# Mixer block: convolution, gated recurrence, memory attention, then product-key expert lookup

A Trainium2 kernel in raw Bass, and a series of changes to it. Each change is traced through the code, then its result is given.

`plan()` produces one list of steps, and TensorE, ScalarE and VectorE each walk it in their own instruction stream, acting on the steps that concern them. The sync queue loads the inputs and streams weight blocks through the four slots of `W`; TensorE multiplies into two alternating banks per ring, `bankA` and `bankB`, while ScalarE and VectorE work on the results. `A_full` and `B_full` count the filled pieces, and `A_free` and `B_free` count the released ones. Further semaphores such as `sq_done`, `root`, `h_done` and `m_done` order individual hand-overs between engines. In the retrieval part GpSimd gathers rows into the six slots of `ring`, VectorE forms dot products with them, and TensorE accumulates the weighted rows in `wide`.

## The inputs

The reference program's inputs, by name, type and shape:

~~~text
x: float32 [1, 512, 1024]
mem: float32 [1, 256, 1024]
norm_mix_g: float32 [1, 1024]
w_in: float32 [1, 1024, 7680]
hg_lb: float32 [2, 2, 512]
hg_norm_g: float32 [1, 512]
sc_conv_w: float32 [1, 3, 512]
mem_norm_g: float32 [1, 1024]
w_mem_kv: float32 [1, 1024, 1024]
w_branch: float32 [1, 3, 512, 1024]
w_out: float32 [1, 1024, 1024]
norm_ffn_g: float32 [1, 1024]
peer_w_q: float32 [1, 1024, 2048]
peer_sub_keys: float32 [1, 8, 2, 128, 128]
peer_u: float32 [1, 16384, 1024]
peer_v: float32 [1, 16384, 1024]
final_norm_g: float32 [1024]
~~~

## The kernel

This version passes the check below. Parts that the changes do not touch are left out, as marked.

~~~python
from contextlib import ExitStack
import numpy as np
import concourse.bass as bass
from concourse import mybir
F32 = mybir.dt.float32
U32 = mybir.dt.uint32
BF16 = mybir.dt.bfloat16
ALU = mybir.AluOpType
ACT = mybir.ActivationFunctionType
AX_X = mybir.AxisListType.X
P = 128
T = 512
D = 1024
KD = D // P
NT = T // P
HALF = 256
TPH = HALF // P
HALVES = T // HALF
NMEM = 256
H = 4
CH = 64
NCH = T // CH
BW = 512
BC = BW // P
EPS = 1e-6
NEG = -3.0e38
HP = 16
PH = 8
NK = 128
TOP = 16
SLOTS = PH * TOP
RING = 6
GROUP = 2
QH = 4
HQ = PH // QH
SHARE = {"best": 5.0, "look": 4.0, "conv": 2.6, "mq": 2.6, "branch": 3.8, "logits": 2.0, "values": 2.0, "hg": 4.0,
         "wout": 2.6, "ffn": 2.0, "turn": 1.5, "query": 2.6, "keys": 1.0}
FIRST_END = (24, 48, 72)
MORE_END = (24, 48, 72)
WSLOTS = 4
WCOLS = 256
CAND_ROWS = ((0, 1, 16), (1, 1, 8), (2, 1, 5), (3, 1, 4), (4, 4, 3), (8, 8, 1))
NCAND = sum(ni * nj for _, ni, nj in CAND_ROWS)
COL_Q, COL_V, COL_F, COL_B, COL_HG, COL_SB, COL_SC, COL_SH, COL_MQ, COL_GATE = (BW * i for i in range(10))
C_ID, C_ONE, C_IOTA = 0, 128, 256
C_N = C_IOTA + NCAND
S_MF, S_MB, S_KEEP = 0, 128, 256
S_N = S_KEEP + T
V_MIX, V_MEM, V_LB, V_HG, V_CONV = 0, 8, 16, 32, 36
V_N = 48
BRANCH_ORDER = (1, 2, 0)
def constants():
    c, m = np.zeros((P, C_N), np.float32), np.zeros((P, S_N), np.float32)
    c[:, C_ID:C_ID + P] = np.eye(P)
    c[:, C_ONE:C_ONE + P] = 1.0
    s, t = np.arange(P)[:, None], np.arange(P)[None, :]
    same = s // CH == t // CH
    m[:, S_MF:S_MF + P] = same & (s <= t)
    m[:, S_MB:S_MB + P] = same & (s >= t)
    m[:, S_KEEP:S_KEEP + T] = np.arange(T) % CH != 0
    c[:, C_IOTA:] = np.arange(NCAND)
    return c, m
def plan():
    steps = [("norm_mem",), ("norm_in",)]
    steps += [("kv", b) for b in range(4)]
    steps += [("z", d, b) for d in range(2) for b in range(2)]
    steps += [("q", b) for b in range(2)] + [("v", b) for b in range(2)]
    def mixers(f):
        conv = [("conv", f, ch // 2, ch % 2, w) for ch in range(BC) for w in "ChB"]
        mq = [("mq", f, h // 2, h % 2) for h in range(H)]
        att = [(k, f, *h) for h in range(H) for k, h in (("logits", (h,)), ("hg", (h // 2, h % 2)), ("values", (h,)))]
        br = {n: [("branch", f, n, b, c) for b in range(4) for c in range(2)] for n in range(3)}
        return conv, mq, att, br
    def tail(f):
        return [("wout", f, b, t) for b in range(4) for t in range(TPH)] + [("ffn", f)], \
            [("turn", f, t) for t in range(TPH)]
    def scores(f, g):
        return [s for b in (2 * g, 2 * g + 1) for s in (("query", f, b, 0), ("query", f, b, 1), ("keys", f, b))]
    def topk(t, g):
        return [("best", t, g), ("look", t, g)]
# ... lines 81 to 92 left out
    def mixed(main, other, every):
        out, other = [], list(other)
        for i, s in enumerate(main):
            out.append(s)
            if (i + 1) % every == 0 and other:
                out.append(other.pop(0))
        return out + other
# ... lines 100 to 124 left out
    def spread(todo, until):
        start, done, whole = slot, 0.0, sum(SHARE[s[0]] for s in todo)
        for s in todo:
            done += SHARE[s[0]]
            n = round(done / whole * (until - start)) + start - slot
            gather(min(n - n % 2, 4))
            steps.append(s)
# ... lines 132 to 147 left out
def tensor_order(steps):
    steps = list(steps)
    for i in range(len(steps) - 1):
        a, b = steps[i:i + 2]
        if a[0] == "gather" and a[3] <= RING and chunks_of(b):
            steps[i:i + 2] = b, a
    return steps
def chunks_of(step):
    k = step[0]
    if k in ("norm_in", "norm_mem"):
        return [("A", step)]
    if k == "kv":
        return [("A", (*step, c)) for c in range(2)]
    if k in ("z", "q"):
        return [("A", (*step, c)) for c in range(2)]
    if k == "v":
        return [("A", (*step, t)) for t in range(NT)]
    if k == "conv":
        return [("A" if step[4] == "C" else "B", step)]
    if k in ("mq", "query"):
        return [("A", step)]
    if k == "branch":
        return [("A", (*step, "gate")), ("B", (*step, "br"))]
    if k == "hg":
        return [("A", (*step, "z")), ("A", (*step, "ss"))]
    if k == "wout":
        return [("B", step)]
    if k in ("turn", "keys"):
        return [("A", (*step, g)) for g in range(2)]
    return []
# ... lines 178 to 201 left out
def build(nc, a, out):
# ... lines 203 to 220 left out
    with ExitStack() as ctx:
        def sb(name, shape, dt=F32):
            return ctx.enter_context(nc.sbuf_tensor(name, shape, dt))
        def sem(name):
            return ctx.enter_context(nc.semaphore(name))
# ... lines 226 to 234 left out
        W = sb("W", [P, WSLOTS, KD * WCOLS])
# ... lines 236 to 246 left out
        WIN = HALF + 1
# ... lines 248 to 257 left out
        AR = RING * 2 * D + NT * D + TPH * D + 3 * HP * TOP + 2 * PH * NCAND + 3 * SLOTS + TOP * NCAND + 2 * NT * SLOTS
        arena = sb("arena", [P, AR])
        at = [0]
        def cut(n):
            at[0] += n
            assert at[0] <= AR, at[0]
            return arena[:, at[0] - n:at[0]]
# ... lines 265 to 273 left out
        PT = [cut(NT * P) for _ in range(2)]
        state = [cut(NCH * P).rearrange("p (n e) -> p n e", n=NCH) for _ in range(2)]
        decay = [cut(NCH) for _ in range(2)]
        hcst = cut(S_N)
        at[0] = 0
        ring = cut(RING * 2 * D).rearrange("p (s n) -> p s n", s=RING)
# ... lines 280 to 282 left out
        ti = cut(HP * TOP).bitcast(U32).rearrange("p (s k) -> p s k", s=HP)
        cs, ci = (cut(PH * NCAND).rearrange("p (h c) -> p h c", h=PH) for _ in range(2))
        bs, posf = (cut(SLOTS).rearrange("p (h k) -> p h k", h=PH) for _ in range(2))
        pos = cut(SLOTS).bitcast(U32).rearrange("p (h k) -> p h k", h=PH)
        eq = cut(TOP * NCAND).rearrange("p (k c) -> p k c", k=TOP)
        gate = cut(NT * SLOTS).rearrange("p (t s) -> p t s", t=NT)
        idx = cut(NT * SLOTS).bitcast(U32).rearrange("p (t s) -> p t s", t=NT)
        banks = [ctx.enter_context(nc.psum_tensor(f"bank{i}", [P, 512], F32)) for i in range(6)]
        wide = ctx.enter_context(nc.psum_tensor("wide", [P, 1024], F32))
        bankA, bankB = banks[0:2], banks[2:4]
        tp, scb = banks[4], banks[5]
        x_in, c_in, mem_in, late_in = sem("x_in"), sem("c_in"), sem("mem_in"), sem("late_in")
        w_in = [sem(f"w_in{i}") for i in range(WSLOTS)]
        A_full, A_free = sem("A_full"), sem("A_free")
        B_full, B_free = sem("B_full"), sem("B_free")
        v_ord, a_ord = sem("v_ord"), sem("a_ord")
        sq_done, root, eps_done, lb_exp = sem("sq_done"), sem("root"), sem("eps_done"), sem("lb_exp")
        h_done, m_done = sem("h_done"), sem("m_done")
        lb_done = sem("lb_done")
        zero_done = sem("zero_done")
        logf_done = sem("logf_done")
        dsub, exps, prods = sem("dsub"), sem("exps"), sem("prods")
        kd_turned, kd_copied = sem("kd_turned"), sem("kd_copied")
        sc_made, sc_masked = sem("sc_made"), sem("sc_masked")
        ds_made, st_done = sem("ds_made"), sem("st_done")
        o_made, o_kept = sem("o_made"), sem("o_kept")
        y1_done = sem("y1_done")
        lg_made, mx_done, pexp, pnorm = sem("lg_made"), sem("mx_done"), sem("pexp"), sem("pnorm")
        p_turned, pT_done, pv_made, y2_done = sem("p_turned"), sem("pT_done"), sem("pv_made"), sem("y2_done")
        osq_done, y0_done = sem("osq_done"), sem("y0_done")
        x_nat, opened = sem("x_nat"), sem("opened")
        ssq_done, h2_done = sem("ssq_done"), sem("h2_done")
        gd_done, ge_done, idx_done, gate_done = sem("gd_done"), sem("ge_done"), sem("idx_done"), sem("gate_done")
        landed = [sem(f"landed{i}") for i in range(RING)]
        staged, seen = sem("staged"), sem("seen")
        dot, gel, wgt, dia, used = sem("dot"), sem("gel"), sem("wgt"), sem("dia"), sem("used")
        drained, fsq, fdone, out_done = sem("drained"), sem("fsq"), sem("fdone"), sem("out_done")
        top1_done, lb_diff = sem("top1_done"), sem("lb_diff")
        last_before_hg = {}
        for f in range(HALVES):
            before = steps[:steps.index(("hg", f, 0, 0))]
            last_before_hg[f] = [key for s in before for r, key in chunks_of(s) if r == "B"][-1]
        full = {"A": A_full, "B": B_full}
        free = {"A": A_free, "B": B_free}
        def n_of(r, key):
            return place[r][key] + 1
        def bank_of(r, key):
            return (bankA if r == "A" else bankB)[place[r][key] % 2]
        def wblock(step, i):
            b = block_of[step, i]
            kc = blocks[b][2] // P
            return W[:, b % WSLOTS, 0:kc * WCOLS].rearrange("p (k n) -> p k n", k=kc)
        def window(f):
            return (0, 0 + HALF + 1, 1) if f == 0 else (HALF - 1, HALF + 1, 0)
        src = {"in": a["w_in"], "kv": a["w_kv"], "br": a["w_br"], "out": a["w_out"], "pq": a["w_pq"]}
        xn = a["x"].rearrange("(t p) n -> t p n", p=P)
        outn = out.rearrange("b (t p) n -> (b t) p n", p=P)
        def land_count(g):
            return 16 * (g // RING + 1)
        block = ctx.enter_context(nc.Block())
        @block.sync
        def _(sp):
            sp.dma_start(memT, a["memT"].rearrange("(k p) t -> p k t", p=P)).then_inc(mem_in, 16)
            sp.dma_start(cst[:, :], a["cst"]).then_inc(c_in, 16)
            sp.dma_start(vec[:, :], a["vec"]).then_inc(c_in, 16)
            xT_v = a["xT"].rearrange("(k p) t -> p k t", p=P)
            for i in range(4):
                sp.dma_start(hT[:, 2 * i:2 * i + 2, :], xT_v[:, 2 * i:2 * i + 2, :]).then_inc(x_in, 16)
            sp.dma_start(hcst, a["hcst"]).then_inc(c_in, 16)
            xload_at = {block_of[("wout", f, 0, 0), 0]: f for f in range(HALVES)}
            for b, (name, r0, rows, c0, cols) in enumerate(blocks):
                if b >= WSLOTS:
                    r, key = block_end[b - WSLOTS]
                    sp.wait_ge(full[r], n_of(r, key))
                kc = rows // P
                sp.dma_start(W[:, b % WSLOTS, 0:kc * cols].rearrange("p (k n) -> p k n", k=kc),
                             src[name][r0:r0 + rows, c0:c0 + cols].rearrange("(k p) n -> p k n", p=P))\
                  .then_inc(w_in[b % WSLOTS], 16)
                if b == 5:
                    sp.dma_start(keys[:, :], a["keys"]).then_inc(late_in, 16)
                    sp.dma_start(g_ffn[:, :], a["g_ffn"]).then_inc(late_in, 16)
                    sp.dma_start(g_fin[:, :], a["g_fin"]).then_inc(late_in, 16)
                if b in xload_at:
                    f = xload_at[b]
                    if f == 0:
                        sp.wait_ge(o_kept, H)
                    else:
                        sp.wait_ge(opened, TPH * f)
                        sp.wait_ge(h2_done, TPH * f)
                    for t in range(TPH):
                        sp.dma_start(x2[:, t, :], xn[TPH * f + t]).then_inc(x_nat, 16)
            sp.wait_ge(out_done, 16 * NT)
        @block.gpsimd
        def _(pool):
            def issue(t, k, s, it):
                g = t * SLOTS + k
                pool.wait_ge(used, it * RING + (g + 1))
                col = idx[:, t, bass.ds(it * RING + k, 1)] if not isinstance(it, int) else idx[:, t, k:k + 1]
                nc.gpsimd.tensor_copy(stage[:, s, :], col).then_inc(staged, 1)
                pool.wait_ge(staged, it * RING + (g + 1))
                pool.sem_inc(seen, 1)
                pool.indirect_dma_start(ring[:, s, :], None, a["uv"],
                                        bass.IndirectOffsetOnAxis(ap=stage[:, s, :], axis=0)).then_inc(landed[s], 16)
            n = SLOTS // QH
            for t in range(NT):
                for g in range(QH):
                    pool.wait_ge(idx_done, QH * t + g + 1)
                    k = n * g
                    with pool.Fori(0, n // RING) as it:
                        for i in range(RING):
                            issue(t, k + i, (t * SLOTS + k + i) % RING, it)
                    for i in range(n // RING * RING, n):
                        issue(t, k + i, (t * SLOTS + k + i) % RING, 0)
        @block.tensor
        def _(pe):
            mm = nc.tensor.matmul
            def open_piece(r, key):
                n = n_of(r, key)
                if n > 2:
                    pe.wait_ge(free[r], n - 2)
                return bank_of(r, key)
            def need_weights(step, i):
                b = block_of[step, i]
                pe.wait_ge(w_in[b % WSLOTS], 16 * (b // WSLOTS + 1))
                return wblock(step, i)
            def project(r, key, outp, lhs, rhs, kc=KD):
                for k in range(kc):
                    last = mm(outp, lhs(k), rhs(k), start=(k == 0), stop=(k == kc - 1))
                last.then_inc(full[r], 1)
            def products(t, k, s, it):
                g = t * SLOTS + k
                pe.wait_ge(dia, it * RING + (g + 1))
                for c in range(2):
                    last = mm(wide[:, 512 * c:512 * c + 512], diag[:, s, :], ring[:, s, D + 512 * c:D + 512 * c + 512],
                              start=False, stop=False, skip_group_check=True)
                last.then_inc(used, 1)
            for step in tensor_order(steps):
                kind = step[0]
                pieces = chunks_of(step)
                if kind in ("norm_in", "norm_mem"):
                    bank = open_piece(*pieces[0])
                    sq, n, c0 = (sqx, T, KD) if kind == "norm_in" else (sqm, NMEM, 0)
                    pe.wait_ge(c_in, 48)
                    for k in range(KD):
                        pe.wait_ge(sq_done, c0 + k + 1)
                        last = mm(bank[:, 0:n], ones, sq[:, k, :], start=(k == 0), stop=(k == KD - 1))
                    last.then_inc(A_full, 1)
                elif kind == "kv":
                    b = step[1]
                    w = need_weights(step, 0)
                    pe.wait_ge(m_done, KD)
                    for c in range(2):
                        r, key = pieces[c]
                        bank = open_piece(r, key)
                        if b < 2:
                            project(r, key, bank[:, 0:NMEM], lambda k: w[:, k, c * P:c * P + P], lambda k: memT[:, k, :])
                        else:
                            project(r, key, bank[:, 0:WCOLS], lambda k: memT[:, k, c * P:c * P + P], lambda k: w[:, k, :])
                elif kind in ("z", "q"):
                    w = need_weights(step, 0)
                    pe.wait_ge(h_done, KD)
                    for c in range(2):
                        r, key = pieces[c]
                        bank = open_piece(r, key)
                        project(r, key, bank[:, :], lambda k: w[:, k, c * P:c * P + P], lambda k: hT[:, k, :])
                elif kind == "v":
                    w = need_weights(step, 0)
                    for t in range(NT):
                        r, key = pieces[t]
                        bank = open_piece(r, key)
                        project(r, key, bank[:, 0:WCOLS], lambda k: hT[:, k, t * P:t * P + P], lambda k: w[:, k, :])
                elif kind == "conv":
                    _, f, b, c, which = step
# ... lines 456 to 480 left out
                elif kind == "hg":
# ... lines 482 to 490 left out
                    pe.wait_ge(osq_done, f * H + h + 1)
                    mm(bank[:, 0:HALF], ones, tmp[:, c, :], start=True, stop=True).then_inc(A_full, 1)
                elif kind == "intra":
                    _, h, d = step
# ... lines 495 to 516 left out
                elif kind == "o":
# ... lines 518 to 520 left out
                    for j in range(NT):
                        cols = slice(j * P, j * P + P)
                        vj = v[:, j, h * P:h * P + P]
                        mm(tp[:, cols], vj, PT[0][:, cols], start=True, stop=False, skip_group_check=True)
                        last = mm(tp[:, cols], vj, PT[1][:, cols], start=False, stop=False, skip_group_check=True)
                        work = [(d, n) for n in (2 * j, 2 * j + 1) for d in range(2)
                                if not (d == 0 and n == 0) and not (d == 1 and n == NCH - 1)]
                        for d, n in work:
                            cc = slice(n * CH, n * CH + CH)
# ... lines 530 to 532 left out
                elif kind == "logits":
                    _, f, h = step
                    u = H * f + h
                    pe.wait_ge(A_free, n_of("A", ("mq", f, h // 2, h % 2)))
                    if u >= 1:
                        pe.wait_ge(pexp, TPH * u)
                    else:
                        pe.wait_ge(sc_masked, 2 * H)
                    for t in range(TPH):
                        last = mm(scb[:, t * NMEM:(t + 1) * NMEM], mqT[:, h, t * P:t * P + P], mkT[:, h, :],
                                  start=True, stop=True)
                    last.then_inc(lg_made, 1)
                elif kind == "values":
                    _, f, h = step
                    u = H * f + h
                    if u >= 1:
                        pe.wait_ge(y2_done, u)
                    else:
                        pe.wait_ge(o_kept, H)
                    pe.wait_ge(pnorm, u + 1)
                    for m in range(2):
                        for t in range(TPH):
                            last = nc.tensor.transpose(tp[:, m * HALF + t * P:m * HALF + t * P + P],
                                                       prob[:, t, m * P:m * P + P], ident)
                    last.then_inc(p_turned, 1)
                    pe.wait_ge(pT_done, u + 1)
                    for m in range(2):
                        last = mm(tp[:, 0:HALF], mv[:, m, h * P:h * P + P], probT[:, m, :], start=(m == 0), stop=(m == 1))
                    last.then_inc(pv_made, 1)
                elif kind == "wout":
                    _, f, b, t = step
                    w = need_weights(step, 0)
                    pe.wait_ge(B_free, n_of("B", ("branch", f, BRANCH_ORDER[-1], 3, 1, "br")))
                    r, key = pieces[0]
                    bank = open_piece(r, key)
                    project(r, key, bank[:, 0:WCOLS], lambda k: merged[:, k, t * P:t * P + P], lambda k: w[:, k, :])
                elif kind == "turn":
                    _, f, t = step
                    for g, (r, key) in enumerate(pieces):
                        bank = open_piece(r, key)
                        pe.wait_ge(h2_done, TPH * f + t + 1)
                        for k in range(4):
                            last = nc.tensor.transpose(bank[:, k * P:k * P + P],
                                                       h2[:, TPH * f + t, (4 * g + k) * P:(4 * g + k + 1) * P], ident)
                        last.then_inc(A_full, 1)
                elif kind == "query":
                    _, f, b, c = step
                    w = need_weights(step, 0)
                    pe.wait_ge(A_free, n_of("A", ("turn", f, TPH - 1, 1)))
                    r, key = pieces[0]
                    bank = open_piece(r, key)
                    project(r, key, bank[:, 0:HALF], lambda k: w[:, k, c * P:c * P + P], lambda k: merged[:, k, :])
                elif kind == "keys":
                    _, f, b = step
                    pe.wait_ge(late_in, 48)
                    for c, (r, key) in enumerate(pieces):
                        hp = 2 * b + c
                        bank = open_piece(r, key)
                        pe.wait_ge(A_free, n_of("A", ("query", f, b, c)))
                        for t in range(TPH):
                            last = mm(bank[:, t * P:t * P + P], qpT[:, c, t * P:t * P + P], keys[:, hp * NK:hp * NK + NK],
                                      start=True, stop=True)
                        last.then_inc(A_full, 1)
                elif kind == "open":
                    t = step[1]
# ... lines 598 to 600 left out
                    else:
                        pe.wait_ge(drained, t)
                    pe.wait_ge(B_free, n_of("B", ("wout", t // TPH, 3, TPH - 1)))
                    for c in range(2):
                        last = mm(wide[:, 512 * c:512 * c + 512], ident, x2[:, t % TPH, 512 * c:512 * c + 512],
# ... lines 606 to 619 left out
        def _(act):
            done = [0]
            af = nc.scalar.activation
            def then_wait(ins):
                done[0] += 1
                ins.then_inc(a_ord, 1)
                act.wait_ge(a_ord, done[0])
            def turn_in(r, key):
                act.wait_ge(full[r], n_of(r, key))
                return bank_of(r, key)
            def gather_body(t, k, n, it):
                g = t * SLOTS + k
                for c in range(0, n, GROUP):
# ... lines 633 to 637 left out
                    for i in range(c, c + m):
                        s = (g + i) % RING
                        col = gate[:, t, k + i:k + i + 1] if isinstance(it, int) else gate[:, t, bass.ds(it * RING + (k + i), 1)]
                        af(acts[:, 2, s:s + 1], acts[:, 1, s:s + 1], ACT.Copy, scale=col).then_inc(wgt, 1)
                    act.wait_ge(wgt, it * RING + (g + c + m))
                    for i in range(c, c + m):
                        s = (g + i) % RING
                        af(diag[:, s, :], ident, ACT.Copy, scale=acts[:, 2, s:s + 1]).then_inc(dia, 1)
            for step in steps:
                kind = step[0]
                pieces = chunks_of(step)
                if kind in ("norm_in", "norm_mem"):
                    raw, sq, n, there, done_, full_in = (hT, sqx, T, h_done, 64, x_in) if kind == "norm_in" else \
                        (memT, sqm, NMEM, m_done, 16, mem_in)
                    act.wait_ge(full_in, done_)
                    for k in range(KD):
                        af(sq[:, k, :], raw[:, k, :], ACT.Square).then_inc(sq_done, 1)
                    act.wait_ge(eps_done, 1)
                    bank = turn_in(*pieces[0])
                    af(bank[:, 0:n], bank[:, 0:n], ACT.Sqrt, scale=1.0 / D, bias=eps[:, :]).then_inc(root, 1)
                    act.wait_ge(there, KD)
                    act.sem_inc(A_free, 1)
                    if kind == "norm_in":
                        act.wait_ge(lb_diff, 2)
                        af(lbs[:, 0:2, :], lbs[:, 0:2, :], ACT.Exp).then_inc(lb_exp, 1)
                elif kind == "kv":
                    for c in range(2):
                        bank = turn_in(*pieces[c])
                        b = step[1]
                        dst = mkT[:, 2 * b + c, :] if b < 2 else mv[:, c, (b - 2) * WCOLS:(b - 1) * WCOLS]
                        af(dst, bank[:, 0:NMEM], ACT.Copy).then_inc(A_free, 1)
                elif kind == "z":
                    _, d, b = step
                    for c in range(2):
                        h = 2 * b + c
                        bank = turn_in(*pieces[c])
                        af(sig[:, d, h, :], bank[:, :], ACT.Sigmoid)
                        af(sgn[:, d, h, :], bank[:, :], ACT.Sigmoid, scale=-1.0).then_inc(A_free, 1)
# ... lines 676 to 683 left out
                elif kind == "logf":
                    act.wait_ge(lb_done, 1)
                    act.wait_ge(A_free, n_of("A", ("z", 1, 1, 1)))
                    for h in range(H):
                        for d in range(2):
# ... lines 689 to 747 left out
                elif kind == "branch":
# ... lines 749 to 751 left out
                    if len(before) == 2:
                        act.wait_ge(B_free, n_of("B", before[0]))
                    if n != BRANCH_ORDER[0]:
                        act.wait_ge(y0_done, H * (f + 1))
                    af(gsb[:, c, :], bank[:, 0:HALF], ACT.Sigmoid).then_inc(A_free, 1)
                elif kind == "hg":
                    _, f, b, c = step
                    h = 2 * b + c
                    act.wait_ge(o_kept, H)
                    act.wait_ge(B_free, n_of("B", last_before_hg[f]))
                    if f * H + h >= 2:
                        act.wait_ge(y0_done, f * H + h - 1)
                    af(tmp[:, c, :], oT[:, h, f * HALF:(f + 1) * HALF], ACT.Square).then_inc(osq_done, 1)
                    bank = turn_in(*pieces[0])
                    af(csb[:, c, 0:HALF], bank[:, 0:HALF], ACT.Silu).then_inc(A_free, 1)
                    bank = turn_in(*pieces[1])
                    af(gsb[:, c, :], bank[:, 0:HALF], ACT.Sqrt, scale=1.0 / P, bias=eps[:, :]).then_inc(A_free, 1)
                elif kind == "ffn":
                    f = step[1]
                    for t in range(TPH):
                        act.wait_ge(B_free, n_of("B", ("wout", f, 3, TPH - 1)))
                        then_wait(af(junk[:, :], x2[:, t, :], ACT.Square, accum_out=tiny[:, 8 + t:9 + t]))
                        af(tiny[:, 10 + t:11 + t], tiny[:, 8 + t:9 + t], ACT.Sqrt, scale=1.0 / D,
                           bias=eps[:, :]).then_inc(ssq_done, 1)
# ... lines 776 to 781 left out
                elif kind == "query":
                    _, f, b, c = step
                    bank = turn_in(*pieces[0])
                    if b or f:
                        act.wait_ge(A_full, n_of("A", ("keys", f, b - 1, c) if b else ("keys", f - 1, HP // 2 - 1, c)))
                    af(qpT[:, c, :], bank[:, 0:HALF], ACT.Copy).then_inc(A_free, 1)
                elif kind == "keys":
# ... lines 789 to 810 left out
                elif kind == "last":
                    t = step[1]
                    act.wait_ge(drained, t + 1)
                    then_wait(af(junk[:, :], h2[:, t, :], ACT.Square, accum_out=tiny[:, 16:17]))
                    af(tiny[:, 17:18], tiny[:, 16:17], ACT.Sqrt, scale=1.0 / D, bias=eps[:, :]).then_inc(fsq, 1)
                    act.wait_ge(fdone, t + 1)
# ... lines 817 to 819 left out
        def _(dve):
            done = [0]
            ve = nc.vector
            def tick(ins):
                done[0] += 1
                ins.then_inc(v_ord, 1)
            def settle():
                dve.wait_ge(v_ord, done[0])
            def link(ins):
                tick(ins)
                settle()
            def turn_in(r, key):
                dve.wait_ge(full[r], n_of(r, key))
                return bank_of(r, key)
            def dots(t, k, n, it):
                for i in range(n):
                    g = t * SLOTS + k + i
                    s = g % RING
                    dve.wait_ge(landed[s], it * 16 + land_count(g))
                    ve.tensor_tensor_reduce(ring[:, s, 0:D], ring[:, s, 0:D], h2[:, t, :], 1.0, 0.0, ALU.mult, ALU.add,
                                            acts[:, 0, s:s + 1]).then_inc(dot, 1)
            for step in steps:
                kind = step[0]
                pieces = chunks_of(step)
                if kind == "norm_mem":
                    dve.wait_ge(c_in, 48)
                    l0, l1 = vec[:, V_LB:V_LB + 8], vec[:, V_LB + 8:V_LB + 16]
                    ve.memset(eps[:, :], EPS).then_inc(eps_done, 1)
                    link(ve.tensor_tensor(lbs[:, 2, :], l0, l1, ALU.max))
                    ve.tensor_tensor(lbs[:, 0, :], l0, lbs[:, 2, :], ALU.subtract).then_inc(lb_diff, 1)
                    ve.tensor_tensor(lbs[:, 1, :], l1, lbs[:, 2, :], ALU.subtract).then_inc(lb_diff, 1)
                if kind in ("norm_in", "norm_mem"):
                    src_t, n, g0, dn = (hT, T, V_MIX, h_done) if kind == "norm_in" else (memT, NMEM, V_MEM, m_done)
                    r, key = pieces[0]
                    bank = turn_in(r, key)
                    dve.wait_ge(root, n_of(r, key))
                    link(ve.reciprocal(bank[:, 0:n], bank[:, 0:n]))
                    for k in range(KD):
                        last = ve.scalar_tensor_tensor(out=src_t[:, k, :], in0=src_t[:, k, :], scalar=vec[:, g0 + k:g0 + k + 1],
                                                       in1=bank[:, 0:n], op0=ALU.mult, op1=ALU.mult)
                        last.then_inc(dn, 1)
                elif kind == "kv" and step[1] == 0:
                    dve.wait_ge(lb_exp, 1)
                    link(ve.tensor_tensor(lbs[:, 2, :], lbs[:, 0, :], lbs[:, 1, :], ALU.add))
                    link(ve.reciprocal(lbs[:, 2, :], lbs[:, 2, :]))
                    link(ve.tensor_tensor(lbs[:, 0, :], lbs[:, 0, :], lbs[:, 2, :], ALU.mult))
                    ve.tensor_scalar(lbs[:, 1, :], lbs[:, 0, :], -1.0, 1.0, ALU.mult, ALU.add).then_inc(lb_done, 1)
                    for d in range(2):
                        tick(ve.memset(PT[d][:, :], 0.0))
                    for d in range(2):
                        ve.memset(kdn[d][:, :, :, :], 0.0).then_inc(zero_done, 1)
                    ve.memset(ub[:, :, :], 0.0).then_inc(zero_done, 1)
                elif kind == "elem":
                    _, h, d = step
                    u = 2 * h + d
                    dve.wait_ge(logf_done, u + 1)
                    dve.wait_ge(A_free, n_of("A", ("q", 1, 1)))
                    if h >= 1:
                        dve.wait_ge(o_made, h)
                    lf = sig[:, d, h, :]
                    G = cumG[d]
                    if d == 0:
                        link(ve.tensor_tensor_scan(G[:, :], hcst[:, S_KEEP:S_KEEP + T], lf, 0.0, ALU.mult, ALU.add))
                    else:
                        link(ve.tensor_tensor_scan(G[:, ::-1], hcst[:, S_KEEP:S_KEEP + T], lf[:, ::-1], 0.0, ALU.mult, ALU.add))
                    mid, end = (CH // 2 - 1, CH - 1) if d == 0 else (CH // 2, 0)
                    Gc = G[:, :].rearrange("p (n c) -> p n c", c=CH)
                    ve.tensor_tensor(dref[d][:, :].rearrange("p (n c) -> p n c", c=CH), Gc,
# ... lines 888 to 927 left out
                elif kind == "conv" and step[4] == "h":
# ... lines 929 to 931 left out
                    bank = turn_in(*pieces[0])
                    dve.wait_ge(A_free, n_of("A", (*step[:4], "C")))
                    dve.wait_ge(zero_done, 3)
                    if f == 1 and b == 0:
                        link(ve.memset(ub[:, c, HALF + 1:HALF + 2], 0.0))
                    ve.tensor_tensor(ub[:, c, c0:c0 + n], csb[:, c, 0:n], bank[:, 0:n], ALU.mult).then_inc(B_free, 1)
                    dve.wait_ge(B_free, n_of(*pieces[0]))
                    w = [vec[:, V_CONV + 4 * j + ch:V_CONV + 4 * j + ch + 1] for j in range(3)]
                    yc = y[1][:, ch, :]
# ... lines 941 to 952 left out
                elif kind == "logits":
# ... lines 954 to 962 left out
                    for t in range(TPH):
                        ins = ve.tensor_scalar(prob[:, t, :], prob[:, t, :], tiny[:, 6 + t:7 + t], None, ALU.mult)
                        tick(ins) if t == 0 else ins.then_inc(pnorm, 1)
                elif kind == "branch":
                    _, f, n, b, c = step
                    dc = 2 * b + c
                    dve.wait_ge(A_free, n_of(*pieces[0]))
                    bank = turn_in(*pieces[1])
                    if n == BRANCH_ORDER[0]:
# ... lines 972 to 975 left out
                elif kind == "hg":
                    _, f, b, c = step
                    h = 2 * b + c
                    dve.wait_ge(A_free, n_of(*pieces[1]))
                    link(ve.reciprocal(gsb[:, c, :], gsb[:, c, :]))
                    link(ve.scalar_tensor_tensor(out=gsb[:, c, :], in0=oT[:, h, f * HALF:(f + 1) * HALF],
# ... lines 982 to 984 left out
                elif kind == "wout":
# ... lines 986 to 988 left out
                    cols = slice(b * WCOLS, (b + 1) * WCOLS)
                    ve.tensor_tensor(x2[:, t, cols], x2[:, t, cols], bank[:, 0:WCOLS], ALU.add).then_inc(B_free, 1)
                elif kind == "ffn":
                    f = step[1]
# ... lines 993 to 998 left out
                elif kind == "best":
                    _, t, g = step
                    f, tl = t // TPH, t % TPH
                    dve.wait_ge(A_free, n_of("A", ("keys", f, 2 * g + 1, 1)))
                    hps = range(2 * HQ * g, 2 * HQ * (g + 1))
                    hs = range(HQ * g, HQ * (g + 1))
                    sc = lambda hp: score[:, tl, hp * NK:hp * NK + NK]
                    def best16(items, value, where, source):
                        for o_ in (0, 8):
                            settle()
                            for i in items:
                                tick(ve.max(value[:, i, o_:o_ + 8], source(i)))
                            settle()
                            for i in items:
                                tick(ve.max_index(where[:, i, o_:o_ + 8], value[:, i, o_:o_ + 8], source(i)))
                            if o_ == 0:
                                settle()
                                for i in items:
                                    tick(ve.match_replace(source(i), value[:, i, 0:8], source(i), NEG))
# ... lines 1018 to 1081 left out
def kernel(**inp):
    import numpy as _np
    import concourse.bacc as _bacc
    from concourse.bass_utils import run_bass_kernel_spmd as _run
    def cols(v_):
        return _np.asarray(v_).reshape(-1, P).T
    g = {k: _np.asarray(v_) for k, v_ in inp.items()}
# ... lines 1089 to 1100 left out
    args = {k: nc.dram_tensor(f"in_{k}", v_.shape, F32, kind="ExternalInput").ap() for k, v_ in arrays.items()}
    out = nc.dram_tensor("out_y", (1, T, D), F32, kind="ExternalOutput").ap()
# ... lines 1103 to 1106 left out
~~~

## The check

Each version is built for the chip and then run in the instruction-level simulator with its race detector on. The run must end, and the outputs must be finite and agree with the reference within bounds. A version can fail by a data race (a PSUM bank conflict among them), a semaphore race, a deadlock, NaN or inf, wrong values, a read of memory that it has not written, or a refusal by the build. The simulator fills memory that was never written with NaN and refuses most reads of bytes that still belong to an earlier tile.

## Change 1, to the kernel above

~~~diff
--- before.py
+++ after.py
@@ -422,11 +422,11 @@
                 if kind in ("norm_in", "norm_mem"):
                     bank = open_piece(*pieces[0])
                     sq, n, c0 = (sqx, T, KD) if kind == "norm_in" else (sqm, NMEM, 0)
-                    pe.wait_ge(c_in, 48)
+                    pe.wait_ge(c_in, 32)
                     for k in range(KD):
                         pe.wait_ge(sq_done, c0 + k + 1)
                         last = mm(bank[:, 0:n], ones, sq[:, k, :], start=(k == 0), stop=(k == KD - 1))
-                    last.then_inc(A_full, 1)
+                    last.then_inc(full[pieces[0][0]], 1)
                 elif kind == "kv":
                     b = step[1]
                     w = need_weights(step, 0)
@@ -542,7 +542,7 @@
                         last = mm(scb[:, t * NMEM:(t + 1) * NMEM], mqT[:, h, t * P:t * P + P], mkT[:, h, :],
                                   start=True, stop=True)
                     last.then_inc(lg_made, 1)
-                elif kind == "values":
+                elif kind == "turn_p":
                     _, f, h = step
                     u = H * f + h
                     if u >= 1:
@@ -555,6 +555,9 @@
                             last = nc.tensor.transpose(tp[:, m * HALF + t * P:m * HALF + t * P + P],
                                                        prob[:, t, m * P:m * P + P], ident)
                     last.then_inc(p_turned, 1)
+                elif kind == "values":
+                    _, f, h = step
+                    u = H * f + h
                     pe.wait_ge(pT_done, u + 1)
                     for m in range(2):
                         last = mm(tp[:, 0:HALF], mv[:, m, h * P:h * P + P], probT[:, m, :], start=(m == 0), stop=(m == 1))
~~~

TensorE's wait on `c_in` before the norm matmuls drops from 48 to 32, the `A_full` increment is written through `full`, and the transposes of `prob` move from the `values` branch into a new `turn_p` branch. Two things are to be checked: whether `c_in` at 32 means that `ones` has landed, and whether the steps from `plan()` raise `p_turned` before each head's wait on `pT_done`.

Three loads add 16 each to `c_in`: `cst`, `vec` and, behind four loads of `hT`, `hcst`. The sync queue issues them with no wait between. The Trainium skill's DMA page states that a DMA's 16 increments come from engines that finish independently, and that completion is not FIFO per issuing engine. A count of 32 out of 48 can therefore come from `cst` and `vec`, or include increments of `hcst` while part of `cst` is still owed. The matmuls behind `pe.wait_ge(c_in, 32)` read `ones`, and the following `sq_done` waits count only ScalarE's squares. The wait does not establish that `ones` has landed: a semaphore race.

The printed `att` list makes `logits`, `hg` and `values` for each head, and `SHARE` has no entry `turn_p`. A `values` step from that list now starts at `pe.wait_ge(pT_done, u + 1)` without the transposes that raise `p_turned`, which is a second fault if no line left out adds `turn_p` steps. `("norm_mem",)` heads the step list, so TensorE meets the `c_in` wait first.

Verdict: it fails with a semaphore race.

Result: the version failed with a semaphore race.

~~~text
SemaphoreRace: PE (I-2104) waits for semaphore $101 c_in >= 32, which can be met by SP (I-53) (incremented it to 16), SP (I-54) (incremented it to 32) and also by SP (I-54) (incremented it to 32), SP (I-59) (incremented it to 48): on hardware the wait may pass after either.
~~~

## Change 2, to the kernel above

This one passes the check and is taken as given; a later change starts from it.

~~~diff
--- before.py
+++ after.py
@@ -660,6 +660,10 @@
                     if kind == "norm_in":
                         act.wait_ge(lb_diff, 2)
                         af(lbs[:, 0:2, :], lbs[:, 0:2, :], ACT.Exp).then_inc(lb_exp, 1)
+                elif kind == "square_in":
+                    act.wait_ge(x_in, 64)
+                    for k in range(KD):
+                        af(sqx[:, k, :], hT[:, k, :], ACT.Square).then_inc(sq_done, 1)
                 elif kind == "kv":
                     for c in range(2):
                         bank = turn_in(*pieces[c])
~~~

## Change 3, on top of change 2

~~~diff
--- before.py
+++ after.py
@@ -61,8 +61,7 @@
     c[:, C_IOTA:] = np.arange(NCAND)
     return c, m
 def plan():
-    steps = [("norm_mem",), ("norm_in",)]
-    steps += [("kv", b) for b in range(4)]
+    steps = [("norm_mem",), ("square_in",), ("kv", 0), ("kv", 1), ("norm_in",), ("kv", 2), ("kv", 3)]
     steps += [("z", d, b) for d in range(2) for b in range(2)]
     steps += [("q", b) for b in range(2)] + [("v", b) for b in range(2)]
     def mixers(f):
@@ -292,6 +291,7 @@
         bankA, bankB = banks[0:2], banks[2:4]
         tp, scb = banks[4], banks[5]
         x_in, c_in, mem_in, late_in = sem("x_in"), sem("c_in"), sem("mem_in"), sem("late_in")
+        hc_in = sem("hc_in")
         w_in = [sem(f"w_in{i}") for i in range(WSLOTS)]
         A_full, A_free = sem("A_full"), sem("A_free")
         B_full, B_free = sem("B_full"), sem("B_free")
@@ -342,23 +342,27 @@
         block = ctx.enter_context(nc.Block())
         @block.sync
         def _(sp):
-            sp.dma_start(memT, a["memT"].rearrange("(k p) t -> p k t", p=P)).then_inc(mem_in, 16)
-            sp.dma_start(cst[:, :], a["cst"]).then_inc(c_in, 16)
-            sp.dma_start(vec[:, :], a["vec"]).then_inc(c_in, 16)
-            xT_v = a["xT"].rearrange("(k p) t -> p k t", p=P)
-            for i in range(4):
-                sp.dma_start(hT[:, 2 * i:2 * i + 2, :], xT_v[:, 2 * i:2 * i + 2, :]).then_inc(x_in, 16)
-            sp.dma_start(hcst, a["hcst"]).then_inc(c_in, 16)
-            xload_at = {block_of[("wout", f, 0, 0), 0]: f for f in range(HALVES)}
-            for b, (name, r0, rows, c0, cols) in enumerate(blocks):
-                if b >= WSLOTS:
-                    r, key = block_end[b - WSLOTS]
-                    sp.wait_ge(full[r], n_of(r, key))
+            def load_block(b):
+                name, r0, rows, c0, cols = blocks[b]
                 kc = rows // P
                 sp.dma_start(W[:, b % WSLOTS, 0:kc * cols].rearrange("p (k n) -> p k n", k=kc),
                              src[name][r0:r0 + rows, c0:c0 + cols].rearrange("(k p) n -> p k n", p=P))\
                   .then_inc(w_in[b % WSLOTS], 16)
+            sp.dma_start(memT, a["memT"].rearrange("(k p) t -> p k t", p=P)).then_inc(mem_in, 16)
+            sp.dma_start(cst[:, :], a["cst"]).then_inc(c_in, 16)
+            sp.dma_start(vec[:, :], a["vec"]).then_inc(c_in, 16)
+            load_block(0)
+            xT_v = a["xT"].rearrange("(k p) t -> p k t", p=P)
+            for i in range(4):
+                sp.dma_start(hT[:, 2 * i:2 * i + 2, :], xT_v[:, 2 * i:2 * i + 2, :]).then_inc(x_in, 16)
+            xload_at = {block_of[("wout", f, 0, 0), 0]: f for f in range(HALVES)}
+            for b in range(1, len(blocks)):
+                if b >= WSLOTS:
+                    r, key = block_end[b - WSLOTS]
+                    sp.wait_ge(full[r], n_of(r, key))
+                load_block(b)
                 if b == 5:
+                    sp.dma_start(hcst, a["hcst"]).then_inc(hc_in, 16)
                     sp.dma_start(keys[:, :], a["keys"]).then_inc(late_in, 16)
                     sp.dma_start(g_ffn[:, :], a["g_ffn"]).then_inc(late_in, 16)
                     sp.dma_start(g_fin[:, :], a["g_fin"]).then_inc(late_in, 16)
@@ -422,7 +426,7 @@
                 if kind in ("norm_in", "norm_mem"):
                     bank = open_piece(*pieces[0])
                     sq, n, c0 = (sqx, T, KD) if kind == "norm_in" else (sqm, NMEM, 0)
-                    pe.wait_ge(c_in, 48)
+                    pe.wait_ge(c_in, 32)
                     for k in range(KD):
                         pe.wait_ge(sq_done, c0 + k + 1)
                         last = mm(bank[:, 0:n], ones, sq[:, k, :], start=(k == 0), stop=(k == KD - 1))
@@ -647,11 +651,11 @@
                 kind = step[0]
                 pieces = chunks_of(step)
                 if kind in ("norm_in", "norm_mem"):
-                    raw, sq, n, there, done_, full_in = (hT, sqx, T, h_done, 64, x_in) if kind == "norm_in" else \
-                        (memT, sqm, NMEM, m_done, 16, mem_in)
-                    act.wait_ge(full_in, done_)
-                    for k in range(KD):
-                        af(sq[:, k, :], raw[:, k, :], ACT.Square).then_inc(sq_done, 1)
+                    n, there = (T, h_done) if kind == "norm_in" else (NMEM, m_done)
+                    if kind == "norm_mem":
+                        act.wait_ge(mem_in, 16)
+                        for k in range(KD):
+                            af(sqm[:, k, :], memT[:, k, :], ACT.Square).then_inc(sq_done, 1)
                     act.wait_ge(eps_done, 1)
                     bank = turn_in(*pieces[0])
                     af(bank[:, 0:n], bank[:, 0:n], ACT.Sqrt, scale=1.0 / D, bias=eps[:, :]).then_inc(root, 1)
@@ -846,7 +850,7 @@
                 kind = step[0]
                 pieces = chunks_of(step)
                 if kind == "norm_mem":
-                    dve.wait_ge(c_in, 48)
+                    dve.wait_ge(c_in, 32)
                     l0, l1 = vec[:, V_LB:V_LB + 8], vec[:, V_LB + 8:V_LB + 16]
                     ve.memset(eps[:, :], EPS).then_inc(eps_done, 1)
                     link(ve.tensor_tensor(lbs[:, 2, :], l0, l1, ALU.max))
@@ -856,13 +860,14 @@
                     src_t, n, g0, dn = (hT, T, V_MIX, h_done) if kind == "norm_in" else (memT, NMEM, V_MEM, m_done)
                     r, key = pieces[0]
                     bank = turn_in(r, key)
-                    dve.wait_ge(root, n_of(r, key))
+                    dve.wait_ge(root, 1 + (kind == "norm_in"))
                     link(ve.reciprocal(bank[:, 0:n], bank[:, 0:n]))
                     for k in range(KD):
                         last = ve.scalar_tensor_tensor(out=src_t[:, k, :], in0=src_t[:, k, :], scalar=vec[:, g0 + k:g0 + k + 1],
                                                        in1=bank[:, 0:n], op0=ALU.mult, op1=ALU.mult)
                         last.then_inc(dn, 1)
-                elif kind == "kv" and step[1] == 0:
+                elif step == ("z", 0, 0):
+                    dve.wait_ge(hc_in, 16)
                     dve.wait_ge(lb_exp, 1)
                     link(ve.tensor_tensor(lbs[:, 2, :], lbs[:, 0, :], lbs[:, 1, :], ALU.add))
                     link(ve.reciprocal(lbs[:, 2, :], lbs[:, 2, :]))
~~~

The squares of `hT` become a `square_in` step, `norm_in` moves behind two `kv` steps, weight block 0 loads earlier, and `hcst` loads later on its own semaphore `hc_in`. Two things are to be checked: whether every read of `hcst` is ordered behind the `hc_in` wait at step `("z", 0, 0)`, and whether the waits on `root`, `A_full` and `A_free` match the new step order.

One DMA adds to `hc_in`, so 16 means all of `hcst` has landed. VectorE waits for it at `("z", 0, 0)` and raises `lb_done` afterwards. The printed scans that read `hcst` are VectorE's own in `elem`, and they wait for `logf_done`, whose ScalarE branch waits for `lb_done`. The load stands behind block 5, whose wait needs only `kv` 1's second piece, `A_full` at 5, so nothing before it needs that VectorE step. `c_in` keeps two loads, and 32 is their full sum.

`square_in` has no piece, so the A pieces run `norm_mem` 1, `kv` 0 and 1 as 2 to 5, `norm_in` 6. ScalarE adds to `A_free` in this same order. TensorE opens piece 6 at `A_free` 4, when piece 4 has left that bank. `root` receives one increment per norm, matching the waits of 1 and 2. `sq_done` reaches 8 in `norm_mem` and 16 in `square_in`, matching `c0 + k + 1`, and VectorE rescales `hT` only after `A_full` reaches 6, behind those squares.

Verdict: it passes the check.

Result: the version passed the check.

## Change 4, on top of change 3

~~~diff
--- before.py
+++ after.py
@@ -651,11 +651,11 @@
                 kind = step[0]
                 pieces = chunks_of(step)
                 if kind in ("norm_in", "norm_mem"):
-                    n, there = (T, h_done) if kind == "norm_in" else (NMEM, m_done)
-                    if kind == "norm_mem":
-                        act.wait_ge(mem_in, 16)
-                        for k in range(KD):
-                            af(sqm[:, k, :], memT[:, k, :], ACT.Square).then_inc(sq_done, 1)
+                    raw, sq, n, there, done_, full_in = (hT, sqx, T, h_done, 64, x_in) if kind == "norm_in" else \
+                        (memT, sqm, NMEM, m_done, 16, mem_in)
+                    act.wait_ge(full_in, done_)
+                    for k in range(KD):
+                        af(sq[:, k, :], raw[:, k, :], ACT.Square).then_inc(sq_done, 1)
                     act.wait_ge(eps_done, 1)
                     bank = turn_in(*pieces[0])
                     af(bank[:, 0:n], bank[:, 0:n], ACT.Sqrt, scale=1.0 / D, bias=eps[:, :]).then_inc(root, 1)
~~~

ScalarE's shared norm branch again waits for its input and squares it for both `norm_mem` and `norm_in`, while the `square_in` branch and its step stay. Two things are to be checked: whether TensorE's waits on `sq_done` put its reads of `sqx` after every write of `sqx`, and whether `hT` still holds the raw input whenever ScalarE squares it.

ScalarE's increments of `sq_done` now run 8 in `norm_mem`, 8 in `square_in` and 8 more in `norm_in`. TensorE's `norm_in` matmuls wait for `c0 + k + 1`, which is 9 to 16, and `square_in` alone supplies these. They may therefore read `sqx` as soon as piece 6 opens, at `A_free` 4, which ScalarE reaches with the first copy of `kv` 1. ScalarE then arrives at `norm_in`, where `act.wait_ge(full_in, done_)` is already met by `x_in` at 64, and writes `sqx[:, 0, :]` again. Its last wait on TensorE was `A_full` at 5, for `kv` 1; the `turn_in` for piece 6 stands after the squares. Nothing orders this write behind TensorE's read of the same slice: a data race on `sqx`.

VectorE overwrites `hT` only after `root` reaches 2, and that `Sqrt` stands behind the repeated squares in ScalarE's strict FIFO queue. `hT` is still raw, so the rewritten values equal the old ones, but the write is still not ordered against the read, and the race detector refuses it.

Verdict: it fails with a data race.

Result: the version failed with a data race.

~~~text
RaceCondition: Single-core race (core 0)
WRITE(arena) without proper synchronization with prior op READ(arena) which is PE instruction #41, but this WRITE is only synchronized with PE instructions through #40.
Prior Instruction I-2162 :  PE Matmult wait:S[sq_done]>=9 out=[dt.float32@bank1_set:[[512, 128], [1, 512]]] in=[dt.float32@arena_set:[[22304, 128], [1, 512]], dt.float32@cst_set+128:[[309, 128], [1, 128]]] start_tensor_calc=True stop_tensor_calc=False tile_size=(128, 128) tile_position=(0, 0) 
Current Instruction I-5952 : ACT Activation wait:S[x_in]>=64 out=[dt.float32@arena_set:[[22304, 128], [1, 512]]] in=[dt.float32@hT_set:[[4096, 128], [1, 512]], 0, 1, 0] func=ActivationFunctionType.Square  update:S[sq_done]++1
~~~
